# A change to a kernel

A Trainium2 kernel in Tile for eight cores. Each change is traced through the code before it is run; then its result is given, and at the end why.

## The inputs

From the reference program:

~~~python
D_MODEL = 1024
BATCH = 1
SEQ = 1024
DEPTH = 1
A_W = D_MODEL // 2
CONV_A = 31
B_W = D_MODEL // 2
CONV_B = 3
C_HEADS = 8
C_HEAD_DIM = 64
C_W = C_HEADS * C_HEAD_DIM
Q_BLOCK = 128
M_HEADS = 4
M_HEAD_DIM = 64
M_W = M_HEADS * M_HEAD_DIM
MEM_LEN = 256
N_BRANCH = 4
ALPHA = (2.0 * DEPTH) ** 0.25
BETA = (8.0 * DEPTH) ** -0.25
LN_EPS = 1e-5
SPLITS = (
    2 * A_W, A_W,
    B_W, B_W, B_W, B_W,
    C_W, C_W, C_W, C_HEADS, C_W,
    M_W, M_W,
    N_BRANCH * D_MODEL,
)
IN_COLS = sum(SPLITS)
SPLIT_CUTS = tuple(int(c) for c in np.cumsum(SPLITS)[:-1])
kernel_name = 'hybrid_gated_conformer_shortconv_fox_memxattn'
_drawn_inputs = setup_float32
def setup_float32(seed: int = 0) -> dict:
    key = jax.random.key(0)
    ks = jax.random.split(key, 20)
    f32 = jnp.float32
    nrm = lambda k, shape, scale: jax.random.normal(k, shape, f32) * scale
    return {
        'x': nrm(ks[0], (BATCH, SEQ, D_MODEL), 1.0),
        'mem': nrm(ks[1], (BATCH, MEM_LEN, D_MODEL), 1.0),
        'w_in': nrm(ks[2], (DEPTH, D_MODEL, IN_COLS), D_MODEL ** -0.5),
        'b_forget': jax.random.uniform(ks[3], (DEPTH, C_HEADS), f32, 1.0, 5.0),
        'conv_a_w': nrm(ks[4], (DEPTH, CONV_A, A_W), CONV_A ** -0.5),
        'conv_a_b': nrm(ks[5], (DEPTH, A_W), 0.02),
        'ln_a_g': 1.0 + nrm(ks[6], (DEPTH, A_W), 0.05),
        'ln_a_b': nrm(ks[7], (DEPTH, A_W), 0.02),
        'conv_b_w': nrm(ks[8], (DEPTH, CONV_B, B_W), CONV_B ** -0.5),
        'w_kv_mem': nrm(ks[9], (DEPTH, D_MODEL, 2 * M_W), D_MODEL ** -0.5),
        'mem_ln_g': 1.0 + nrm(ks[10], (D_MODEL,), 0.05),
        'mem_ln_b': nrm(ks[11], (D_MODEL,), 0.02),
        'p_a': nrm(ks[12], (DEPTH, A_W, D_MODEL), BETA * A_W ** -0.5),
        'p_b': nrm(ks[13], (DEPTH, B_W, D_MODEL), BETA * B_W ** -0.5),
        'p_c': nrm(ks[14], (DEPTH, C_W, D_MODEL), BETA * C_W ** -0.5),
        'p_m': nrm(ks[15], (DEPTH, M_W, D_MODEL), BETA * M_W ** -0.5),
        'w_out': nrm(ks[16], (DEPTH, D_MODEL, D_MODEL), BETA * D_MODEL ** -0.5),
        'ln_g': 1.0 + nrm(ks[17], (DEPTH, D_MODEL), 0.05),
        'ln_b': nrm(ks[18], (DEPTH, D_MODEL), 0.02),
    }
def setup_float32(seed=0):
    import zlib
    import numpy as np
    out = dict(_drawn_inputs(seed))
    spreads = {}
    factors = {'mem': 5.878,
     'b_forget': 188.16,
     'conv_a_b': 64.0,
     'ln_a_g': 200.0,
     'ln_a_b': 200.0,
     'w_kv_mem': 5.636,
     'mem_ln_g': 8.0,
     'mem_ln_b': 22.44,
     'p_m': 5.514,
     'ln_b': 2.909,
     'conv_a_w': 2.865,
     'conv_b_w': 8.0,
     'p_b': 8.0,
     'p_c': 64.0}
    for name, (base, spread) in spreads.items():
        noise = np.random.default_rng([zlib.crc32(name.encode()), seed]).standard_normal(out[name].shape)
        drawn = base * np.exp(spread * noise) if base else spread * noise
        out[name] = __import__('jax').numpy.asarray(drawn.astype(out[name].dtype))
    for name, factor in factors.items():
        out[name] = (out[name] * factor).astype(out[name].dtype)
    return out
def setup_inputs():
    return {k: jnp.asarray(v).astype(jnp.bfloat16) for k, v in setup_float32(0).items()}
~~~

## The kernel

This version passes the check below.

~~~python
import concourse.bass as bass
from concourse import mybir
BF = mybir.dt.bfloat16
F32 = mybir.dt.float32
ALU = mybir.AluOpType
ACT = mybir.ActivationFunctionType
AX = mybir.AxisListType
ds = bass.ds
GROUPS = [list(range(8))]
ALPHA = 2.0 ** 0.25
EPS = 1e-5
O_AU, O_AV, O_AG = 0, 512, 1024
O_BH, O_BB, O_BC, O_BG = 1536, 2048, 2560, 3072
O_Q, O_K, O_V, O_F, O_CG = 3584, 4096, 4608, 5120, 5128
O_MQ, O_MG, O_G = 5640, 5896, 6152
def input_shard_spec():
    return {}
def kernel(tc, ins, outs):
    nc = tc.nc
    x = ins["x"][0]
    mem = ins["mem"][0]
    w_in = ins["w_in"][0].rearrange("(k p) c -> p k c", p=128)
    out = outs[0][0]
    pid = nc.partition_id()
    c64 = pid * 64
    cp = tc.sbuf_pool(name="const", bufs=1)
    rp = tc.sbuf_pool(name="roll", bufs=2)
    p1 = tc.psum_pool(name="p1", bufs=4)
    p2 = tc.psum_pool(name="p2", bufs=2)
    bp = tc.sbuf_pool(name="big", bufs=9)
    PE_SP = {mybir.EngineType.PE, mybir.EngineType.SP}
    with cp as cp, rp as rp, p1 as p1, p2 as p2, bp as bp, tc.manual_schedule(engines=PE_SP):
        T = lambda shape, dt, name: cp.tile(shape, dt, name=name)
        def big(shape):
            return bp.tile(shape, BF, name="wbig")
        def ps1(dt=F32):
            return p1.tile([128, 512 if dt == F32 else 1024], dt, name="bank")
        def ps2():
            return p2.tile([128, 1024], F32, name="bank2")
        xr = []
        def load_x(lo, hi, srcap):
            for i in range(lo, hi):
                t = rp.tile([128, 1024], BF, name="xr", bufs=8)
                nc.sync.dma_start(out=t[:], in_=srcap[i * 128:(i + 1) * 128, :])
                xr.append(t)
        def wpair(name, o1, o2):
            t = T([128, 8, 128], BF, name)
            nc.sync.dma_start(out=t[:, :, 0:64], in_=w_in[:, :, ds(c64 + o1, 64)])
            nc.sync.dma_start(out=t[:, :, 64:128], in_=w_in[:, :, ds(c64 + o2, 64)])
            return t
        bfg = T([128, 1], BF, "bfg")
        nc.gpsimd.dma_start(
            out=bfg[:], in_=ins["b_forget"][:, ds(pid, 1)].to_broadcast([128, 1])
        )
        rawa = T([32, 128], BF, "rawa")
        rawb = T([4, 128], BF, "rawb")
        nc.vector.memset(rawa[:], 0.0)
        nc.vector.memset(rawb[:], 0.0)
        nc.gpsimd.dma_start(out=rawa[1:32, 0:64], in_=ins["conv_a_w"][0][:, ds(c64, 64)])
        nc.gpsimd.dma_start(out=rawa[0:31, 64:128], in_=ins["conv_a_w"][0][:, ds(c64, 64)])
        nc.gpsimd.dma_start(out=rawb[1:4, 0:64], in_=ins["conv_b_w"][0][:, ds(c64, 64)])
        nc.gpsimd.dma_start(out=rawb[0:3, 64:128], in_=ins["conv_b_w"][0][:, ds(c64, 64)])
        cab16 = T([128, 1], BF, "cab16")
        for h in range(2):
            nc.gpsimd.dma_start(
                out=cab16[64 * h:64 * h + 64, :],
                in_=ins["conv_a_b"][0, ds(c64, 64)].rearrange("(c o) -> c o", o=1),
            )
        lag16 = T([128, 4], BF, "lag16")
        lab16 = T([128, 4], BF, "lab16")
        nc.gpsimd.dma_start(out=lag16[:], in_=ins["ln_a_g"][0].rearrange("(p k) -> p k", k=4))
        nc.gpsimd.dma_start(out=lab16[:], in_=ins["ln_a_b"][0].rearrange("(p k) -> p k", k=4))
        load_x(0, 4, x)
        w_qk = wpair("w_qk", O_Q, O_K)
        load_x(4, 8, x)
        w_vf = T([128, 8, 65], BF, "w_vf")
        nc.sync.dma_start(out=w_vf[:, :, 0:64], in_=w_in[:, :, ds(c64 + O_V, 64)])
        nc.sync.dma_start(out=w_vf[:, :, 64:65], in_=w_in[:, :, ds(pid + O_F, 1)])
        w_a = wpair("w_a", O_AU, O_AV)
        w_cg = wpair("w_cg", O_CG, O_AG)
        w_b1 = wpair("w_b1", O_BC, O_BB)
        w_b2 = wpair("w_b2", O_BH, O_BG)
        xo = T([128, 1024], BF, "xo")
        nc.sync.dma_start(out=xo[:], in_=x[ds(pid * 128, 128), :])
        load_x(0, 2, mem)
        memr = xr[8:]
        w_kv = big([128, 8, 512])
        nc.sync.dma_start(out=w_kv[:], in_=ins["w_kv_mem"][0].rearrange("(k p) c -> p k c", p=128))
        mgb = T([128, 1024], BF, "mgb")
        mbb = T([128, 1024], BF, "mbb")
        nc.sync.dma_start(out=mgb[:], in_=ins["mem_ln_g"][:].unsqueeze(0).to_broadcast([128, 1024]))
        nc.sync.dma_start(out=mbb[:], in_=ins["mem_ln_b"][:].unsqueeze(0).to_broadcast([128, 1024]))
        w_m = big([128, 8, 512])
        nc.sync.dma_start(out=w_m[:], in_=w_in[:, :, O_MQ:O_MQ + 512])
        w_g = []
        for n in (3, 1, 0, 2):
            for h in range(2):
                t = big([128, 8, 512])
                o = O_G + n * 1024 + h * 512
                nc.sync.dma_start(out=t[:], in_=w_in[:, :, o:o + 512])
                w_g.append((n, h, t))
        pw = {}
        for nm, kt in (("p_m", 2), ("p_b", 4), ("p_a", 4), ("p_c", 4)):
            pw[nm] = big([128, kt, 1024])
            pat = "(k p) d -> p k d" if nm == "p_m" else "(p k) d -> p k d"
            nc.sync.dma_start(out=pw[nm][:], in_=ins[nm][0].rearrange(pat, k=kt))
        w_o = [big([128, 4, 1024]) for _ in range(2)]
        for h in range(2):
            nc.sync.dma_start(
                out=w_o[h][:],
                in_=ins["w_out"][0].rearrange("(k p) d -> p k d", p=128)[:, 4 * h:4 * h + 4, :],
            )
        lng = T([128, 1024], BF, "w_qk")
        lnb = T([128, 1024], BF, "w_a")
        nc.sync.dma_start(out=lng[:], in_=ins["ln_g"][0:1, :].to_broadcast([128, 1024]))
        nc.sync.dma_start(out=lnb[:], in_=ins["ln_b"][0:1, :].to_broadcast([128, 1024]))
        ident = T([128, 128], BF, "ident")
        nc.gpsimd.memset(ident[:], 0.0)
        nc.gpsimd.affine_select(out=ident[:], in_=ident[:], compare_op=ALU.not_equal, fill=1.0,
                                base=0, pattern=[[-1, 128]], channel_multiplier=1)
        maskn = T([128, 128], BF, "maskn")
        nc.gpsimd.memset(maskn[:], 0.0)
        nc.gpsimd.affine_select(out=maskn[:], in_=maskn[:], compare_op=ALU.is_ge, fill=-1e30,
                                base=0, pattern=[[-1, 128]], channel_multiplier=1)
        triu = T([128, 128], F32, "triu")
        nc.gpsimd.memset(triu[:], 0.0)
        nc.gpsimd.affine_select(out=triu[:], in_=triu[:], compare_op=ALU.is_gt, fill=1.0,
                                base=0, pattern=[[-1, 128]], channel_multiplier=1)
        onesf = T([128, 128], F32, "onesf")
        nc.gpsimd.memset(onesf[:], 1.0)
        nhalf = T([128, 1], F32, "nhalf")
        nc.gpsimd.memset(nhalf[:], -0.5)
        onesb = T([128, 128], BF, "onesb")
        nc.gpsimd.memset(onesb[:], 1.0)
        rev32 = T([32, 32], BF, "rev32")
        nc.gpsimd.memset(rev32[:], 0.0)
        nc.gpsimd.affine_select(out=rev32[:], in_=rev32[:], compare_op=ALU.not_equal, fill=1.0,
                                base=-31, pattern=[[1, 32]], channel_multiplier=1)
        rev4 = T([4, 4], BF, "rev4")
        nc.gpsimd.memset(rev4[:], 0.0)
        nc.gpsimd.affine_select(out=rev4[:], in_=rev4[:], compare_op=ALU.not_equal, fill=1.0,
                                base=-3, pattern=[[1, 4]], channel_multiplier=1)
        e64 = T([128, 64], BF, "e64")
        nc.vector.tensor_tensor(out=e64[:], in0=ident[:, 0:64], in1=ident[:, 64:128], op=ALU.add)
        cab = T([128, 1], F32, "cab")
        nc.vector.tensor_copy(out=cab[:], in_=cab16[:])
        bff = T([128, 1], F32, "bff")
        nc.vector.tensor_copy(out=bff[:], in_=bfg[:])
        lag = T([128, 4], F32, "lag")
        nc.vector.tensor_scalar(out=lag[:], in0=lag16[:], scalar1=0.5, scalar2=None, op0=ALU.mult)
        lab = T([128, 4], F32, "lab")
        nc.vector.tensor_scalar(out=lab[:], in0=lab16[:], scalar1=0.5, scalar2=None, op0=ALU.mult)
        flip = [0]
        def evac(out_, in_):
            flip[0] ^= 1
            if flip[0]:
                nc.vector.tensor_copy(out=out_, in_=in_)
            else:
                nc.scalar.copy(out=out_, in_=in_)
        def transpose8(dst, src):
            pt = ps1(BF)
            for k in range(8):
                nc.tensor.transpose(pt[:, k * 128:(k + 1) * 128], src[:, k * 128:(k + 1) * 128], ident[:])
            evac(dst, pt[:].rearrange("p (k r) -> p k r", k=8))
        def proj(w, h):
            ps = ps1()
            for k in range(8):
                nc.tensor.matmul(ps[:], lhsT=w[:, k, :], rhs=xT[:, k, h * 512:(h + 1) * 512],
                                 start=(k == 0), stop=(k == 7))
            return ps
        xT = T([128, 8, 1024], BF, "xT")
        qa = T([67, 1024], BF, "qa")
        ka = T([67, 1024], BF, "ka")
        nc.vector.memset(qa[64:67, :], 1.0)
        for h in range(2):
            for i in range(4 * h, 4 * h + 4):
                transpose8(xT[:, :, i * 128:(i + 1) * 128], xr[i])
            ps = proj(w_qk, h)
            sl = slice(h * 512, (h + 1) * 512)
            nc.scalar.mul(out=qa[0:64, sl], in_=ps[0:64, :], mul=0.125)
            nc.vector.tensor_copy(out=ka[0:64, sl], in_=ps[64:128, :])
        v = T([128, 8, 64], BF, "v")
        ft = T([128, 8], F32, "ft")
        for g in range(2):
            ps = ps1()
            for i4 in range(4):
                i = g * 4 + i4
                for k in range(8):
                    nc.tensor.matmul(ps[:, i4 * 65:i4 * 65 + 65], lhsT=xT[:, k, i * 128:(i + 1) * 128],
                                     rhs=w_vf[:, k, :], start=(k == 0), stop=(k == 7))
            pv = ps[:, 0:260].rearrange("p (i c) -> p i c", c=65)
            nc.vector.tensor_copy(out=v[:, g * 4:g * 4 + 4, :], in_=pv[:, :, 0:64])
            nc.vector.tensor_scalar(out=ft[:, g * 4:g * 4 + 4], in0=pv[:, :, 64], scalar1=bff[:],
                                    scalar2=None, op0=ALU.add)
        na = T([128, 8], F32, "na")
        nc.vector.scalar_tensor_tensor(out=na[:], in0=ft[:], scalar=-1.0, in1=ft[:], op0=ALU.mult, op1=ALU.min)
        ef = T([128, 8], F32, "ef")
        nc.scalar.activation(out=ef[:], in_=na[:], func=ACT.Exp)
        l1 = T([128, 8], F32, "l1")
        nc.scalar.activation(out=l1[:], in_=ef[:], func=ACT.Ln, bias=1.0)
        lf = T([128, 8], F32, "lf")
        nc.vector.scalar_tensor_tensor(out=lf[:], in0=ft[:], scalar=0.0, in1=l1[:], op0=ALU.min, op1=ALU.subtract)
        ex = T([128, 9], F32, "ex")
        nc.vector.memset(ex[:, 0:1], 0.0)
        nc.vector.tensor_tensor_scan(out=ex[:, 1:9], data0=onesf[:, 0:8], data1=lf[:], initial=0.0,
                                     op0=ALU.mult, op1=ALU.add)
        def conv_weights(raw, rev, nl, scale, name):
            ps = ps1()
            nc.tensor.matmul(ps[:, 0:nl], lhsT=raw[:], rhs=rev[:], start=True, stop=True)
            val = T([128, nl], BF, name + "v")
            nc.scalar.mul(out=val[:], in_=ps[:, 0:nl], mul=scale)
            wt = T([128, nl, 64], BF, name)
            nc.vector.tensor_tensor(
                out=wt[:],
                in0=val[:].unsqueeze(2).to_broadcast([128, nl, 64]),
                in1=e64[:].unsqueeze(1).to_broadcast([128, nl, 64]),
                op=ALU.mult,
            )
            return wt
        wca = conv_weights(rawa, rev32, 32, 0.5, "wca")
        wcb = conv_weights(rawb, rev4, 4, 1.0, "wcb")
        ha = T([128, 16 + 512], BF, "ha")
        nc.vector.memset(ha[:, 0:16], 0.0)
        def f_a(h):
            ps = proj(w_a, h)
            sg = rp.tile([64, 512], BF, name="sg")
            nc.scalar.activation(out=sg[:], in_=ps[64:128, :], func=ACT.Tanh, scale=0.5)
            for ph in range(2):
                nc.vector.scalar_tensor_tensor(
                    out=ha[64 * ph:64 * ph + 64, 16 + h * 256:16 + h * 256 + 256],
                    in0=sg[:].rearrange("p (t f) -> p t f", f=2)[:, :, ph],
                    scalar=1.0,
                    in1=ps[0:64, :].rearrange("p (t f) -> p t f", f=2)[:, :, ph],
                    op0=ALU.add, op1=ALU.mult)
        send_a = T([64, 8, 2, 128], BF, "send_a")
        send_b = T([64, 8, 2, 128], BF, "send_b")
        gc = T([64, 1024], BF, "gc")
        def f_cg(h):
            ps = proj(w_cg, h)
            th = rp.tile([128, 512], BF, name="th")
            nc.scalar.activation(out=th[:], in_=ps[:], func=ACT.Tanh, scale=0.5)
            nc.vector.scalar_tensor_tensor(out=gc[:, h * 512:(h + 1) * 512], in0=th[0:64, :], scalar=1.0,
                                           in1=ps[0:64, :], op0=ALU.add, op1=ALU.mult)
            nc.vector.scalar_tensor_tensor(
                out=send_a[:, h * 4:h * 4 + 4, 1, :],
                in0=th[64:128, :].rearrange("p (s r) -> p s r", r=128), scalar=1.0,
                in1=ps[64:128, :].rearrange("p (s r) -> p s r", r=128), op0=ALU.add, op1=ALU.mult)
        cva = {}
        def f_conva(part):
            if part == 0:
                cva["ps"] = ps1()
            psa = cva["ps"]
            for s in range(8 * part, 8 * part + 8):
                nc.tensor.matmul(psa[:], lhsT=wca[:, 2 * s:2 * s + 2, :].rearrange("p f c -> p (f c)"),
                                 rhs=ha[:, 16 - s:16 - s + 512], start=(s == 0), stop=(s == 15))
            if part == 1:
                for ph in range(2):
                    nc.scalar.activation(
                        out=send_a[:, :, 0, :].rearrange("p s (t f) -> p s t f", f=2)[:, :, :, ph],
                        in_=psa[64 * ph:64 * ph + 64, :].rearrange("p (s t) -> p s t", s=8),
                        func=ACT.Identity, bias=cab[64 * ph:64 * ph + 64, :])
        recv_a = T([128, 4, 256], BF, "recv_a")
        recv_b = T([128, 4, 256], BF, "recv_b")
        def exchange(recv, send, stream):
            with tc.collective(replica_groups=GROUPS, shared_outs=[recv[:]], sems=1, stream=stream) as cc:
                inc = cc.remote_dma_broadcast_einops(
                    recv[:], send[:].rearrange("p s t r -> p (s t r)"), remote_sem=cc.sems[0],
                    rearrange="R (c k) (S f) -> S (R c) k f", sizes={"k": 4})
                cc.wait_inc(cc.sems[0], inc, acquire=[recv[:]])
        hb = T([128, 16 + 512], BF, "hb")
        gb = T([128, 512], BF, "gb")
        nc.vector.memset(hb[:, 0:16], 0.0)
        bst = {}
        def f_b1(h):
            pA = proj(w_b1, h)
            bcb = rp.tile([128, 512], BF, name="bcb")
            nc.scalar.copy(out=bcb[:], in_=pA[:])
            bst[h] = bcb
        def f_b2(h):
            bcb = bst[h]
            pB = proj(w_b2, h)
            th = rp.tile([128, 512], BF, name="thb")
            nc.scalar.activation(out=th[64:128, :], in_=pB[64:128, :], func=ACT.Tanh, scale=0.5)
            g2 = rp.tile([128, 512], BF, name="g2b")
            nc.vector.scalar_tensor_tensor(out=g2[64:128, :], in0=th[64:128, :], scalar=1.0, in1=pB[64:128, :],
                                           op0=ALU.add, op1=ALU.mult)
            for ph in range(2):
                v2 = lambda a: a.rearrange("p (t f) -> p t f", f=2)[:, :, ph]
                nc.vector.tensor_tensor(out=hb[64 * ph:64 * ph + 64, 16 + h * 256:16 + h * 256 + 256],
                                        in0=v2(bcb[0:64, :]), in1=v2(pB[0:64, :]), op=ALU.mult)
                nc.gpsimd.tensor_tensor(out=gb[64 * ph:64 * ph + 64, h * 256:h * 256 + 256],
                                        in0=v2(bcb[64:128, :]), in1=v2(g2[64:128, :]), op=ALU.mult)
        def f_convb():
            psb = ps1()
            for s in range(2):
                nc.tensor.matmul(psb[:], lhsT=wcb[:, 2 * s:2 * s + 2, :].rearrange("p f c -> p (f c)"),
                                 rhs=hb[:, 16 - s:16 - s + 512], start=(s == 0), stop=(s == 1))
            for ph in range(2):
                nc.vector.tensor_tensor(
                    out=send_b[:, :, 0, :].rearrange("p s (t f) -> p s t f", f=2)[:, :, :, ph],
                    in0=psb[64 * ph:64 * ph + 64, :].rearrange("p (s t) -> p s t", s=8),
                    in1=gb[64 * ph:64 * ph + 64, :].rearrange("p (s t) -> p s t", s=8), op=ALU.mult)
        xTo = T([128, 8, 128], BF, "xTo")
        f_a(0)
        pc = ps1()
        nc.tensor.matmul(pc[:, 0:8], lhsT=triu[:], rhs=lf[:], start=True, stop=False)
        nc.tensor.matmul(pc[:, 0:8], lhsT=onesf[:], rhs=ex[:, 0:8], start=False, stop=True)
        hml = T([128, 8, 3], BF, "hml")
        r1 = T([128, 8], F32, "r1")
        r2 = T([128, 8], F32, "r2")
        nc.vector.tensor_scalar(out=r1[:], in0=pc[:, 0:8], scalar1=-1.0, scalar2=None, op0=ALU.mult)
        nc.vector.tensor_copy(out=hml[:, :, 0], in_=r1[:])
        nc.vector.tensor_tensor(out=r2[:], in0=r1[:], in1=hml[:, :, 0], op=ALU.subtract)
        nc.vector.tensor_copy(out=hml[:, :, 1], in_=r2[:])
        nc.vector.tensor_tensor(out=r1[:], in0=r2[:], in1=hml[:, :, 1], op=ALU.subtract)
        nc.vector.tensor_copy(out=hml[:, :, 2], in_=r1[:])
        f_a(1)
        pr = ps2()
        for j in range(8):
            nc.tensor.matmul(pr[0:3, j * 128:(j + 1) * 128], lhsT=hml[:, j, :], rhs=ident[:], start=True, stop=True)
        nc.vector.tensor_copy(out=ka[64:67, :], in_=pr[0:3, :])
        transpose8(xTo[:], xo)
        def layer_norm_stats(src, mv):
            st = rp.tile([128, 2, 6], F32, name="bnst")
            for h in range(2):
                nc.vector.bn_stats(out=st[:, h, :], in_=src[:, h * 512:(h + 1) * 512])
            nc.vector.bn_aggr(out=mv[:], in_=st[:])
            nc.vector.tensor_scalar(out=mv[:, 1:2], in0=mv[:, 1:2], scalar1=EPS, scalar2=None, op0=ALU.add)
            nc.gpsimd.tensor_tensor(out=mv[:, 1:2], in0=mv[:, 1:2], in1=nhalf[:], op=ALU.pow)
        mnT = T([128, 8, 256], BF, "mnT")
        mns = []
        def mem_ln(t):
            mv = rp.tile([128, 2], F32, name="mv")
            layer_norm_stats(memr[t], mv)
            mf = rp.tile([128, 1024], F32, name="mf", bufs=1)
            mn = rp.tile([128, 1024], BF, name="mn", bufs=2)
            nc.vector.tensor_scalar(out=mf[:], in0=memr[t][:], scalar1=mv[:, 0:1], scalar2=mv[:, 1:2],
                                    op0=ALU.subtract, op1=ALU.mult)
            nc.gpsimd.tensor_tensor(out=mf[:], in0=mf[:], in1=mgb[:], op=ALU.mult)
            nc.gpsimd.tensor_tensor(out=mn[:], in0=mf[:], in1=mbb[:], op=ALU.add)
            mns.append(mn)
        mkT = T([128, 2, 256], F32, "mkT")
        mvv = T([128, 2, 256], BF, "mvv")
        def f_mnt():
            for t in range(2):
                transpose8(mnT[:, :, t * 128:(t + 1) * 128], mns[t])
        def f_mk(j):
            ps = ps1()
            for k in range(8):
                nc.tensor.matmul(ps[:, 0:256], lhsT=w_kv[:, k, j * 128:(j + 1) * 128], rhs=mnT[:, k, :],
                                 start=(k == 0), stop=(k == 7))
            nc.scalar.copy(out=mkT[:, j, :], in_=ps[:, 0:256])
        def f_mv(t):
            ps = ps1()
            for k in range(8):
                nc.tensor.matmul(ps[:, 0:256], lhsT=mnT[:, k, t * 128:(t + 1) * 128], rhs=w_kv[:, k, 256:512],
                                 start=(k == 0), stop=(k == 7))
            nc.scalar.copy(out=mvv[:, t, :], in_=ps[:, 0:256])
        mq = T([128, 2, 128], F32, "mq")
        mgt = T([128, 2, 128], BF, "mgt")
        def f_mq(j):
            ps = ps1()
            for k in range(8):
                nc.tensor.matmul(ps[:, 0:128], lhsT=w_m[:, k, j * 128:(j + 1) * 128], rhs=xTo[:, k, :],
                                 start=(k == 0), stop=(k == 7))
            if j < 2:
                nc.scalar.mul(out=mq[:, j, :], in_=ps[:, 0:128], mul=0.125)
            else:
                th = rp.tile([128, 128], BF, name="thm")
                nc.scalar.activation(out=th[:], in_=ps[:, 0:128], func=ACT.Tanh, scale=0.5)
                nc.vector.scalar_tensor_tensor(out=mgt[:, j - 2, :], in0=th[:], scalar=1.0, in1=ps[:, 0:128],
                                               op0=ALU.add, op1=ALU.mult)
        oN = T([128, 8, 64], BF, "oN")
        S, PB, PT = {}, {}, {}
        def att_s(i):
            n = (i + 1) * 128
            ps = ps2()
            for c0 in range(0, n, 512):
                c1 = min(n, c0 + 512)
                nc.tensor.matmul(ps[:, c0:c1], lhsT=qa[:, i * 128:(i + 1) * 128], rhs=ka[:, c0:c1],
                                 start=True, stop=(c1 < n))
            nc.tensor.matmul(ps[:, n - 128:n], lhsT=ident[:], rhs=maskn[:], start=False, stop=True)
            nm = rp.tile([128, 1], F32, name="nm")
            nc.vector.reduce_max(out=nm[:], in_=ps[:, 0:n], axis=AX.X, negate=True)
            pb = rp.tile([128, 1024], BF, name="pb")
            sm = rp.tile([128, 1], F32, name="sm")
            nc.scalar.activation(out=pb[:, 0:n], in_=ps[:, 0:n], func=ACT.Exp, bias=nm[:], accum_out=sm[:])
            rs = rp.tile([128, 1], F32, name="rs")
            nc.vector.reciprocal(out=rs[:], in_=sm[:])
            PB[i] = (pb, rs)
        def att_t(i):
            n = (i + 1) * 128
            pb = PB[i][0]
            pt = ps1(BF)
            for j in range(i + 1):
                nc.tensor.transpose(pt[:, j * 128:(j + 1) * 128], pb[:, j * 128:(j + 1) * 128], ident[:])
            pbt = rp.tile([128, 1024], BF, name="pbt")
            evac(pbt[:, 0:n], pt[:, 0:n])
            PT[i] = pbt
        def att_v(i):
            pbt, rs = PT[i], PB[i][1]
            po = ps1()
            for j in range(i + 1):
                nc.tensor.matmul(po[:, 0:64], lhsT=pbt[:, j * 128:(j + 1) * 128], rhs=v[:, j, :],
                                 start=(j == 0), stop=(j == i))
            nc.vector.tensor_scalar(out=oN[:, i, :], in0=po[:, 0:64], scalar1=rs[:], scalar2=None, op0=ALU.mult)
        def f_zc():
            pt = ps1(BF)
            for i in range(8):
                nc.tensor.transpose(pt[0:64, i * 128:(i + 1) * 128], oN[:, i, :], ident[:])
            nc.vector.tensor_tensor(out=send_b[:, :, 1, :], in0=pt[0:64, :].rearrange("p (s r) -> p s r", r=128),
                                    in1=gc[:].rearrange("p (s r) -> p s r", r=128), op=ALU.mult)
        gt = T([128, 4, 1024], BF, "gt")
        def f_g(i):
            n, h, w = w_g[i]
            ps = ps1()
            for k in range(8):
                nc.tensor.matmul(ps[:], lhsT=xTo[:, k, :], rhs=w[:, k, :], start=(k == 0), stop=(k == 7))
            nc.scalar.activation(out=gt[:, n, h * 512:(h + 1) * 512], in_=ps[:], func=ACT.Tanh, scale=0.5)
        mem_ln(0)
        mem_ln(1)
        fill = [lambda: f_conva(0), lambda: f_conva(1), lambda: f_cg(0), lambda: f_cg(1), "a",
                lambda: f_b1(0), lambda: f_b2(0), lambda: f_b1(1), lambda: f_b2(1),
                f_mnt, f_convb, lambda: (f_mk(0), f_mk(1)), lambda: (f_mv(0), f_mv(1)),
                lambda: (f_mq(0), f_mq(1)), lambda: (f_mq(2), f_mq(3))] + [(lambda i=i: f_g(i)) for i in range(8)]
        def filler():
            if fill:
                f = fill.pop(0)
                if f == "a":
                    exchange(recv_a, send_a, "a")
                    f = fill.pop(0)
                f()
        att_s(0)
        att_s(1)
        filler()
        for i in range(8):
            att_t(i)
            if i < 6:
                att_s(i + 2)
            filler()
            att_v(i)
            filler()
        f_zc()
        exchange(recv_b, send_b, "b")
        psm = ps2()
        for h in range(4):
            b = 64 * (h % 2)
            sl_ = (h % 2) * 2 + h // 2
            nc.tensor.matmul(psm[:, sl_ * 256:(sl_ + 1) * 256], lhsT=mq[b:b + 64, h // 2, :],
                             rhs=mkT[b:b + 64, h // 2, :], start=True, stop=True)
        mx = T([128, 4], F32, "mx")
        nc.vector.tensor_reduce(out=mx[:], in_=psm[:].rearrange("p (h m) -> p h m", h=4), axis=AX.X, op=ALU.max,
                                negate=True)
        pm = T([128, 4, 256], BF, "pm")
        sm4 = T([128, 4], F32, "sm4")
        for h in range(4):
            nc.scalar.activation(out=pm[:, h, :], in_=psm[:, h * 256:(h + 1) * 256], func=ACT.Exp,
                                 bias=mx[:, h:h + 1], accum_out=sm4[:, h:h + 1])
        rm4 = T([128, 4], F32, "rm4")
        nc.vector.reciprocal(out=rm4[:], in_=sm4[:])
        for h in range(4):
            nc.vector.tensor_scalar(out=pm[:, h, :], in0=pm[:, h, :], scalar1=rm4[:, h:h + 1], scalar2=None,
                                    op0=ALU.mult)
        filler()
        filler()
        pt = ps1(BF)
        for h in range(4):
            for t in range(2):
                o = (h * 2 + t) * 128
                nc.tensor.transpose(pt[:, o:o + 128], pm[:, h, t * 128:(t + 1) * 128], ident[:])
        pmT = T([128, 8, 128], BF, "pmT")
        nc.vector.tensor_copy(out=pmT[:].rearrange("p a b -> p (a b)"), in_=pt[:])
        filler()
        z_m = T([128, 2, 128], BF, "z_m")
        for j in range(2):
            po = ps1()
            for hh in range(2):
                h = 2 * j + hh
                for t in range(2):
                    nc.tensor.matmul(po[64 * hh:64 * hh + 64, 0:128], lhsT=mvv[:, t, h * 64:(h + 1) * 64],
                                     rhs=pmT[:, (hh * 2 + j) * 2 + t, :], start=(t == 0), stop=(t == 1))
            nc.vector.tensor_tensor(out=z_m[:, j, :], in0=po[:, 0:128], in1=mgt[:, j, :], op=ALU.mult)
        filler()
        yv = recv_a[:, :, 0:128]
        agv = recv_a[:, :, 128:256]
        bc4 = lambda a: a.unsqueeze(1).to_broadcast([128, 4, 128])
        ps = ps1()
        for k in range(4):
            nc.tensor.matmul(ps[:, 0:128], lhsT=onesb[:], rhs=yv[:, k, :], start=(k == 0), stop=(k == 3))
        mu = T([128, 128], F32, "mu")
        nc.vector.tensor_scalar(out=mu[:], in0=ps[:, 0:128], scalar1=1.0 / 512, scalar2=None, op0=ALU.mult)
        yc = T([128, 4, 128], F32, "qa")
        nc.vector.tensor_tensor(out=yc[:], in0=yv, in1=bc4(mu[:]), op=ALU.subtract)
        sq = T([128, 4, 128], BF, "sq")
        nc.scalar.activation(out=sq[:], in_=yc[:], func=ACT.Square)
        filler()
        ps = ps1()
        for k in range(4):
            nc.tensor.matmul(ps[:, 0:1], lhsT=sq[:, k, :], rhs=onesb[:, 0:1], start=(k == 0), stop=(k == 3))
        rsc = T([128, 1], F32, "rsc")
        nc.vector.tensor_scalar(out=rsc[:], in0=ps[:, 0:1], scalar1=1.0 / 512, scalar2=EPS, op0=ALU.mult, op1=ALU.add)
        nc.gpsimd.tensor_tensor(out=rsc[:], in0=rsc[:], in1=nhalf[:], op=ALU.pow)
        dg = T([128, 128], F32, "dg")
        nc.vector.tensor_scalar(out=dg[:], in0=ident[:], scalar1=rsc[:], scalar2=None, op0=ALU.mult)
        filler()
        filler()
        ps = ps1()
        nc.tensor.matmul(ps[:, 0:128], lhsT=onesf[:], rhs=dg[:], start=True, stop=True)
        rstd = ps[:, 0:128]
        u = T([128, 4, 128], F32, "ka")
        nc.vector.tensor_tensor(out=u[:], in0=yc[:], in1=bc4(rstd), op=ALU.mult)
        ut = T([128, 4, 128], BF, "ut")
        uh = T([128, 4, 128], BF, "uh")
        for k in range(4):
            nc.scalar.activation(out=ut[:, k, :], in_=u[:, k, :], func=ACT.Tanh, bias=lab[:, k:k + 1],
                                 scale=lag[:, k:k + 1])
            nc.vector.tensor_scalar(out=uh[:, k, :], in0=u[:, k, :], scalar1=lag[:, k:k + 1],
                                    scalar2=lab[:, k:k + 1], op0=ALU.mult, op1=ALU.add)
        za = T([128, 4, 128], BF, "za")
        nc.vector.scalar_tensor_tensor(out=za[:], in0=ut[:], scalar=1.0, in1=uh[:], op0=ALU.add, op1=ALU.mult)
        nc.vector.tensor_tensor(out=za[:], in0=za[:], in1=agv, op=ALU.mult)
        while fill:
            filler()
        acc = rp.tile([128, 1024], F32, name="mf", bufs=1)
        mg = T([128, 1024], BF, "w_b1")
        def branch(n, z, kt, p, first=False, last=False):
            for h in range(2):
                sl = slice(h * 512, (h + 1) * 512)
                ps = ps1()
                for k in range(kt):
                    nc.tensor.matmul(ps[:], lhsT=z[:, k, :], rhs=p[:, k, sl], start=(k == 0), stop=(k == kt - 1))
                if first:
                    nc.vector.scalar_tensor_tensor(out=acc[:, sl], in0=gt[:, n, sl], scalar=1.0, in1=ps[:],
                                                   op0=ALU.add, op1=ALU.mult)
                else:
                    tmp = rp.tile([128, 512], F32, name="xr", bufs=8)
                    nc.vector.scalar_tensor_tensor(out=tmp[:], in0=gt[:, n, sl], scalar=1.0, in1=ps[:],
                                                   op0=ALU.add, op1=ALU.mult)
                    nc.vector.tensor_tensor(out=(mg if last else acc)[:, sl], in0=acc[:, sl], in1=tmp[:], op=ALU.add)
        xs = T([128, 1024], F32, "wca")
        nc.vector.tensor_scalar(out=xs[:], in0=xo[:], scalar1=ALPHA, scalar2=None, op0=ALU.mult)
        zbv = recv_b[:, :, 0:128]
        zcv = recv_b[:, :, 128:256]
        branch(3, z_m[:], 2, pw["p_m"], first=True)
        branch(1, zbv, 4, pw["p_b"])
        branch(0, za[:], 4, pw["p_a"])
        branch(2, zcv, 4, pw["p_c"], last=True)
        mT = T([128, 8, 128], BF, "w_cg")
        pt = ps1(BF)
        for k in range(8):
            nc.tensor.transpose(pt[:, k * 128:(k + 1) * 128], mg[:, k * 128:(k + 1) * 128], ident[:])
        nc.vector.tensor_copy(out=mT[:].rearrange("p a b -> p (a b)"), in_=pt[:])
        rr = xs
        for h in range(2):
            sl = slice(h * 512, (h + 1) * 512)
            ps = ps1()
            for k in range(8):
                nc.tensor.matmul(ps[:], lhsT=mT[:, k, :], rhs=w_o[k // 4][:, k % 4, sl], start=(k == 0), stop=(k == 7))
            nc.vector.scalar_tensor_tensor(out=rr[:, sl], in0=ps[:], scalar=0.25, in1=xs[:, sl],
                                           op0=ALU.mult, op1=ALU.add)
        mv = rp.tile([128, 2], F32, name="mv")
        layer_norm_stats(rr, mv)
        nc.vector.tensor_scalar(out=rr[:], in0=rr[:], scalar1=mv[:, 0:1], scalar2=mv[:, 1:2],
                                op0=ALU.subtract, op1=ALU.mult)
        nc.vector.tensor_tensor(out=rr[:], in0=rr[:], in1=lng[:], op=ALU.mult)
        fin = T([128, 1024], BF, "w_b2")
        nc.vector.tensor_tensor(out=fin[:], in0=rr[:], in1=lnb[:], op=ALU.add)
        allr = cp.tile([128, 8, 1024], BF, name="xT")
        with tc.collective(replica_groups=GROUPS, shared_outs=[allr[:]], sems=1) as cc:
            inc = cc.remote_dma_broadcast_einops(allr[:], fin[:], remote_sem=cc.sems[0], repeat="R p f -> S p R f")
            cc.wait_inc(cc.sems[0], inc, acquire=[allr[:]])
        nc.sync.dma_start(out=out.rearrange("(r p) d -> p r d", p=128), in_=allr[:])
~~~

## The check

Each version is built for the chip and then run in the instruction-level simulator with its race detector on. The run must end, and the outputs must be finite and agree with the reference within bounds. A version can fail by a data race, a semaphore race, a deadlock, NaN or inf, wrong values, a read of memory that it has not written, or a refusal by the build. The simulator fills memory that was never written with NaN and refuses most reads of bytes that still belong to an earlier tile. Tile gives a tile its slot at its first write; tiles of one tag take their slots in the order in which the code first writes them, while other ready work may be reordered; a deadlock over slots is found when the kernel is built. The race detector takes semaphore waits and drains, with what follows from them, as order. Queue order serves between TensorE's matmuls and transposes, except in the row-tile case below; on another engine it does not order a compute instruction's write after an earlier compute instruction's read, whatever the distance. It also counts as data races, when nothing orders them, two engines on one PSUM bank and 32-partition quadrant, reads included; two matmuls from different row tiles of one tiling mode into one bank and quadrant; and two Pool instructions in which different Q7 cores both read or both write the same 16 partitions, the cores being counted from each operand's start partition. A wait on an engine's compute instruction covers its earlier compute instructions. Most reads of SBUF or PSUM bytes last written under another tensor's name are refused, padding included.

## Change 1, to the kernel above

~~~diff
--- before.py
+++ after.py
@@ -21,15 +21,13 @@
     mem = ins["mem"][0]
     w_in = ins["w_in"][0].rearrange("(k p) c -> p k c", p=128)
     out = outs[0][0]
-    pid = nc.partition_id()
-    c64 = pid * 64
     cp = tc.sbuf_pool(name="const", bufs=1)
     rp = tc.sbuf_pool(name="roll", bufs=2)
     p1 = tc.psum_pool(name="p1", bufs=4)
     p2 = tc.psum_pool(name="p2", bufs=2)
     bp = tc.sbuf_pool(name="big", bufs=9)
-    PE_SP = {mybir.EngineType.PE, mybir.EngineType.SP}
-    with cp as cp, rp as rp, p1 as p1, p2 as p2, bp as bp, tc.manual_schedule(engines=PE_SP):
+    ORD = {mybir.EngineType.PE, mybir.EngineType.SP, mybir.EngineType.DVE, mybir.EngineType.Activation}
+    with cp as cp, rp as rp, p1 as p1, p2 as p2, bp as bp, tc.manual_schedule(engines=ORD):
         T = lambda shape, dt, name: cp.tile(shape, dt, name=name)
         def big(shape):
             return bp.tile(shape, BF, name="wbig")
@@ -48,34 +46,14 @@
             nc.sync.dma_start(out=t[:, :, 0:64], in_=w_in[:, :, ds(c64 + o1, 64)])
             nc.sync.dma_start(out=t[:, :, 64:128], in_=w_in[:, :, ds(c64 + o2, 64)])
             return t
-        bfg = T([128, 1], BF, "bfg")
-        nc.gpsimd.dma_start(
-            out=bfg[:], in_=ins["b_forget"][:, ds(pid, 1)].to_broadcast([128, 1])
-        )
-        rawa = T([32, 128], BF, "rawa")
-        rawb = T([4, 128], BF, "rawb")
-        nc.vector.memset(rawa[:], 0.0)
-        nc.vector.memset(rawb[:], 0.0)
-        nc.gpsimd.dma_start(out=rawa[1:32, 0:64], in_=ins["conv_a_w"][0][:, ds(c64, 64)])
-        nc.gpsimd.dma_start(out=rawa[0:31, 64:128], in_=ins["conv_a_w"][0][:, ds(c64, 64)])
-        nc.gpsimd.dma_start(out=rawb[1:4, 0:64], in_=ins["conv_b_w"][0][:, ds(c64, 64)])
-        nc.gpsimd.dma_start(out=rawb[0:3, 64:128], in_=ins["conv_b_w"][0][:, ds(c64, 64)])
-        cab16 = T([128, 1], BF, "cab16")
-        for h in range(2):
-            nc.gpsimd.dma_start(
-                out=cab16[64 * h:64 * h + 64, :],
-                in_=ins["conv_a_b"][0, ds(c64, 64)].rearrange("(c o) -> c o", o=1),
-            )
-        lag16 = T([128, 4], BF, "lag16")
-        lab16 = T([128, 4], BF, "lab16")
-        nc.gpsimd.dma_start(out=lag16[:], in_=ins["ln_a_g"][0].rearrange("(p k) -> p k", k=4))
-        nc.gpsimd.dma_start(out=lab16[:], in_=ins["ln_a_b"][0].rearrange("(p k) -> p k", k=4))
         load_x(0, 4, x)
+        pid = nc.sync.partition_id()
+        c64 = pid * 64
         w_qk = wpair("w_qk", O_Q, O_K)
-        load_x(4, 8, x)
         w_vf = T([128, 8, 65], BF, "w_vf")
         nc.sync.dma_start(out=w_vf[:, :, 0:64], in_=w_in[:, :, ds(c64 + O_V, 64)])
         nc.sync.dma_start(out=w_vf[:, :, 64:65], in_=w_in[:, :, ds(pid + O_F, 1)])
+        load_x(4, 8, x)
         w_a = wpair("w_a", O_AU, O_AV)
         w_cg = wpair("w_cg", O_CG, O_AG)
         w_b1 = wpair("w_b1", O_BC, O_BB)
@@ -140,6 +118,81 @@
         nc.gpsimd.memset(rev4[:], 0.0)
         nc.gpsimd.affine_select(out=rev4[:], in_=rev4[:], compare_op=ALU.not_equal, fill=1.0,
                                 base=-3, pattern=[[1, 4]], channel_multiplier=1)
+        gpid = nc.gpsimd.partition_id()
+        gc64 = gpid * 64
+        bfg = T([128, 1], BF, "bfg")
+        nc.gpsimd.dma_start(
+            out=bfg[:], in_=ins["b_forget"][:, ds(gpid, 1)].to_broadcast([128, 1])
+        )
+        rawa = T([32, 128], BF, "rawa")
+        rawb = T([4, 128], BF, "rawb")
+        nc.gpsimd.memset(rawa[:], 0.0)
+        nc.gpsimd.memset(rawb[:], 0.0)
+        nc.gpsimd.dma_start(out=rawa[1:32, 0:64], in_=ins["conv_a_w"][0][:, ds(gc64, 64)])
+        nc.gpsimd.dma_start(out=rawa[0:31, 64:128], in_=ins["conv_a_w"][0][:, ds(gc64, 64)])
+        nc.gpsimd.dma_start(out=rawb[1:4, 0:64], in_=ins["conv_b_w"][0][:, ds(gc64, 64)])
+        nc.gpsimd.dma_start(out=rawb[0:3, 64:128], in_=ins["conv_b_w"][0][:, ds(gc64, 64)])
+        cab16 = T([128, 1], BF, "cab16")
+        for h in range(2):
+            nc.gpsimd.dma_start(
+                out=cab16[64 * h:64 * h + 64, :],
+                in_=ins["conv_a_b"][0, ds(gc64, 64)].rearrange("(c o) -> c o", o=1),
+            )
+        lag16 = T([128, 4], BF, "lag16")
+        lab16 = T([128, 4], BF, "lab16")
+        nc.gpsimd.dma_start(out=lag16[:], in_=ins["ln_a_g"][0].rearrange("(p k) -> p k", k=4))
+        nc.gpsimd.dma_start(out=lab16[:], in_=ins["ln_a_b"][0].rearrange("(p k) -> p k", k=4))
+        wz = T([128, 512], BF, "pm")
+        nc.vector.memset(wz[:], 0.0)
+        lnw = T([128, 1], F32, "lnw")
+        nc.vector.memset(lnw[:], 1.0)
+        nc.scalar.activation(out=lnw[:], in_=lnw[:], func=ACT.Ln)
+        pw0 = ps2()
+        for _ in range(8):
+            nc.tensor.matmul(pw0[:, 0:512], lhsT=wz[:, 0:128], rhs=wz[:], start=True, stop=True)
+        flip = [0]
+        def evac(out_, in_):
+            flip[0] += 1
+            if flip[0] % 5 in (1, 3, 0):
+                nc.vector.tensor_copy(out=out_, in_=in_)
+            else:
+                nc.scalar.copy(out=out_, in_=in_)
+        def transpose8(dst, src):
+            pt = ps1(BF)
+            for k in range(8):
+                nc.tensor.transpose(pt[:, k * 128:(k + 1) * 128], src[:, k * 128:(k + 1) * 128], ident[:])
+            evac(dst, pt[:].rearrange("p (k r) -> p k r", k=8))
+        def proj(w, h):
+            ps = ps1()
+            for k in range(8):
+                nc.tensor.matmul(ps[:], lhsT=w[:, k, :], rhs=xT[:, k, h * 512:(h + 1) * 512],
+                                 start=(k == 0), stop=(k == 7))
+            return ps
+        xT = T([128, 8, 1024], BF, "xT")
+        qa = T([67, 1024], BF, "qa")
+        ka = T([67, 1024], BF, "ka")
+        nc.gpsimd.memset(qa[64:67, :], 1.0)
+        v = T([128, 8, 64], BF, "v")
+        ft = T([128, 8], F32, "ft")
+        def f_qk(h):
+            ps = proj(w_qk, h)
+            sl = slice(h * 512, (h + 1) * 512)
+            nc.scalar.mul(out=qa[0:64, sl], in_=ps[0:64, :], mul=0.125)
+            nc.vector.tensor_copy(out=ka[0:64, sl], in_=ps[64:128, :])
+        def f_vf(g):
+            ps = ps1()
+            for i4 in range(4):
+                i = g * 4 + i4
+                for k in range(8):
+                    nc.tensor.matmul(ps[:, i4 * 65:i4 * 65 + 65], lhsT=xT[:, k, i * 128:(i + 1) * 128],
+                                     rhs=w_vf[:, k, :], start=(k == 0), stop=(k == 7))
+            pv = ps[:, 0:260].rearrange("p (i c) -> p i c", c=65)
+            nc.vector.tensor_scalar(out=ft[:, g * 4:g * 4 + 4], in0=pv[:, :, 64], scalar1=bff[:],
+                                    scalar2=None, op0=ALU.add)
+            nc.vector.tensor_copy(out=v[:, g * 4:g * 4 + 4, :], in_=pv[:, :, 0:64])
+        for i in range(4):
+            transpose8(xT[:, :, i * 128:(i + 1) * 128], xr[i])
+        f_qk(0)
         e64 = T([128, 64], BF, "e64")
         nc.vector.tensor_tensor(out=e64[:], in0=ident[:, 0:64], in1=ident[:, 64:128], op=ALU.add)
         cab = T([128, 1], F32, "cab")
@@ -150,48 +203,26 @@
         nc.vector.tensor_scalar(out=lag[:], in0=lag16[:], scalar1=0.5, scalar2=None, op0=ALU.mult)
         lab = T([128, 4], F32, "lab")
         nc.vector.tensor_scalar(out=lab[:], in0=lab16[:], scalar1=0.5, scalar2=None, op0=ALU.mult)
-        flip = [0]
-        def evac(out_, in_):
-            flip[0] ^= 1
-            if flip[0]:
-                nc.vector.tensor_copy(out=out_, in_=in_)
-            else:
-                nc.scalar.copy(out=out_, in_=in_)
-        def transpose8(dst, src):
-            pt = ps1(BF)
-            for k in range(8):
-                nc.tensor.transpose(pt[:, k * 128:(k + 1) * 128], src[:, k * 128:(k + 1) * 128], ident[:])
-            evac(dst, pt[:].rearrange("p (k r) -> p k r", k=8))
-        def proj(w, h):
-            ps = ps1()
-            for k in range(8):
-                nc.tensor.matmul(ps[:], lhsT=w[:, k, :], rhs=xT[:, k, h * 512:(h + 1) * 512],
-                                 start=(k == 0), stop=(k == 7))
-            return ps
-        xT = T([128, 8, 1024], BF, "xT")
-        qa = T([67, 1024], BF, "qa")
-        ka = T([67, 1024], BF, "ka")
-        nc.vector.memset(qa[64:67, :], 1.0)
-        for h in range(2):
-            for i in range(4 * h, 4 * h + 4):
-                transpose8(xT[:, :, i * 128:(i + 1) * 128], xr[i])
-            ps = proj(w_qk, h)
-            sl = slice(h * 512, (h + 1) * 512)
-            nc.scalar.mul(out=qa[0:64, sl], in_=ps[0:64, :], mul=0.125)
-            nc.vector.tensor_copy(out=ka[0:64, sl], in_=ps[64:128, :])
-        v = T([128, 8, 64], BF, "v")
-        ft = T([128, 8], F32, "ft")
-        for g in range(2):
-            ps = ps1()
-            for i4 in range(4):
-                i = g * 4 + i4
-                for k in range(8):
-                    nc.tensor.matmul(ps[:, i4 * 65:i4 * 65 + 65], lhsT=xT[:, k, i * 128:(i + 1) * 128],
-                                     rhs=w_vf[:, k, :], start=(k == 0), stop=(k == 7))
-            pv = ps[:, 0:260].rearrange("p (i c) -> p i c", c=65)
-            nc.vector.tensor_copy(out=v[:, g * 4:g * 4 + 4, :], in_=pv[:, :, 0:64])
-            nc.vector.tensor_scalar(out=ft[:, g * 4:g * 4 + 4], in0=pv[:, :, 64], scalar1=bff[:],
-                                    scalar2=None, op0=ALU.add)
+        f_vf(0)
+        for i in range(4, 8):
+            transpose8(xT[:, :, i * 128:(i + 1) * 128], xr[i])
+        f_vf(1)
+        f_qk(1)
+        def conv_weights(raw, rev, nl, scale, name):
+            ps = ps1()
+            nc.tensor.matmul(ps[:, 0:nl], lhsT=raw[:], rhs=rev[:], start=True, stop=True)
+            val = T([128, nl], BF, name + "v")
+            nc.vector.tensor_scalar(out=val[:], in0=ps[:, 0:nl], scalar1=scale, scalar2=None, op0=ALU.mult)
+            wt = T([128, nl, 64], BF, name)
+            nc.gpsimd.tensor_tensor(
+                out=wt[:],
+                in0=val[:].unsqueeze(2).to_broadcast([128, nl, 64]),
+                in1=e64[:].unsqueeze(1).to_broadcast([128, nl, 64]),
+                op=ALU.mult,
+            )
+            return wt
+        wca = conv_weights(rawa, rev32, 32, 0.5, "wca")
+        wcb = conv_weights(rawb, rev4, 4, 1.0, "wcb")
         na = T([128, 8], F32, "na")
         nc.vector.scalar_tensor_tensor(out=na[:], in0=ft[:], scalar=-1.0, in1=ft[:], op0=ALU.mult, op1=ALU.min)
         ef = T([128, 8], F32, "ef")
@@ -204,23 +235,8 @@
         nc.vector.memset(ex[:, 0:1], 0.0)
         nc.vector.tensor_tensor_scan(out=ex[:, 1:9], data0=onesf[:, 0:8], data1=lf[:], initial=0.0,
                                      op0=ALU.mult, op1=ALU.add)
-        def conv_weights(raw, rev, nl, scale, name):
-            ps = ps1()
-            nc.tensor.matmul(ps[:, 0:nl], lhsT=raw[:], rhs=rev[:], start=True, stop=True)
-            val = T([128, nl], BF, name + "v")
-            nc.scalar.mul(out=val[:], in_=ps[:, 0:nl], mul=scale)
-            wt = T([128, nl, 64], BF, name)
-            nc.vector.tensor_tensor(
-                out=wt[:],
-                in0=val[:].unsqueeze(2).to_broadcast([128, nl, 64]),
-                in1=e64[:].unsqueeze(1).to_broadcast([128, nl, 64]),
-                op=ALU.mult,
-            )
-            return wt
-        wca = conv_weights(rawa, rev32, 32, 0.5, "wca")
-        wcb = conv_weights(rawb, rev4, 4, 1.0, "wcb")
         ha = T([128, 16 + 512], BF, "ha")
-        nc.vector.memset(ha[:, 0:16], 0.0)
+        nc.gpsimd.memset(ha[:, 0:16], 0.0)
         def f_a(h):
             ps = proj(w_a, h)
             sg = rp.tile([64, 512], BF, name="sg")
@@ -269,7 +285,7 @@
                 cc.wait_inc(cc.sems[0], inc, acquire=[recv[:]])
         hb = T([128, 16 + 512], BF, "hb")
         gb = T([128, 512], BF, "gb")
-        nc.vector.memset(hb[:, 0:16], 0.0)
+        nc.gpsimd.memset(hb[:, 0:16], 0.0)
         bst = {}
         def f_b1(h):
             pA = proj(w_b1, h)
@@ -417,12 +433,11 @@
             for k in range(8):
                 nc.tensor.matmul(ps[:], lhsT=xTo[:, k, :], rhs=w[:, k, :], start=(k == 0), stop=(k == 7))
             nc.scalar.activation(out=gt[:, n, h * 512:(h + 1) * 512], in_=ps[:], func=ACT.Tanh, scale=0.5)
-        mem_ln(0)
-        mem_ln(1)
         fill = [lambda: f_conva(0), lambda: f_conva(1), lambda: f_cg(0), lambda: f_cg(1), "a",
-                lambda: f_b1(0), lambda: f_b2(0), lambda: f_b1(1), lambda: f_b2(1),
-                f_mnt, f_convb, lambda: (f_mk(0), f_mk(1)), lambda: (f_mv(0), f_mv(1)),
-                lambda: (f_mq(0), f_mq(1)), lambda: (f_mq(2), f_mq(3))] + [(lambda i=i: f_g(i)) for i in range(8)]
+                lambda: f_b1(0), lambda: f_b2(0), f_mnt, lambda: (f_mk(0), f_mk(1)), lambda: (f_mv(0), f_mv(1)),
+                lambda: (f_mq(0), f_mq(1)), lambda: (f_mq(2), f_mq(3)),
+                lambda: f_b1(1), lambda: f_b2(1), f_convb
+                ] + [(lambda i=i: f_g(i)) for i in range(8)]
         def filler():
             if fill:
                 f = fill.pop(0)
@@ -434,6 +449,8 @@
         att_s(1)
         filler()
         for i in range(8):
+            if i in (0, 1):
+                mem_ln(i)
             att_t(i)
             if i < 6:
                 att_s(i + 2)
@@ -536,7 +553,8 @@
                     tmp = rp.tile([128, 512], F32, name="xr", bufs=8)
                     nc.vector.scalar_tensor_tensor(out=tmp[:], in0=gt[:, n, sl], scalar=1.0, in1=ps[:],
                                                    op0=ALU.add, op1=ALU.mult)
-                    nc.vector.tensor_tensor(out=(mg if last else acc)[:, sl], in0=acc[:, sl], in1=tmp[:], op=ALU.add)
+                    eng = nc.vector if last else nc.gpsimd
+                    eng.tensor_tensor(out=(mg if last else acc)[:, sl], in0=acc[:, sl], in1=tmp[:], op=ALU.add)
         xs = T([128, 1024], F32, "wca")
         nc.vector.tensor_scalar(out=xs[:], in0=xo[:], scalar1=ALPHA, scalar2=None, op0=ALU.mult)
         zbv = recv_b[:, :, 0:128]
~~~

### Trace

1. Hunks in order.
 - `pid`/`c64` leave the top; the manual-schedule set `ORD` gains DVE and Activation.
 - The small gpsimd loads move down; `pid = nc.sync.partition_id()` comes after `load_x(0, 4, x)`; `w_vf` loads before `load_x(4, 8, x)`.
 - New `gpid`/`gc64`. `rawa`/`rawb` memsets go to Pool. New `wz` (tag "pm"), `lnw`, `pw0` (tag "bank2") with 8 matmuls. `evac` uses a 5-cycle. `f_qk` and `f_vf` replace two loops.
 - `e64`, `cab`, `bff`, `lag`, `lab` now follow `f_qk(0)`; `f_vf` and `f_qk(1)` are reordered.
 - `conv_weights` moves up; `val` goes to DVE and `wt` to Pool.
 - `ha`/`hb` edge memsets go to Pool.
 - The `fill` list is reordered; `mem_ln(i)` moves into the attention loop.
 - In `branch`, the accumulate goes to Pool except for the last branch.

2. Names. `wpair` reads `c64` when called; its first call, `w_qk`, follows `c64 = pid * 64`. The later `xo` load uses `pid` on the sync queue. The Pool loads use `gpid` and `gc64` only. No old use of `pid` remains on another engine in the printed code.

3. Moved writers. `rawa` is memset whole on Pool, then two DMAs overwrite parts, and the matmul in `conv_weights` comes later. These are tracked tile dependencies on one tensor, and Tile makes their semaphores. `bff` is written from `bfg` before `f_vf(0)`, its first reader. `e64` is written before `conv_weights` reads it, and `rev32`/`rev4` are built earlier still. `qa[64:67, :]` is set by Pool before `att_s(0)`.

4. New tiles. `wz` is [128, 512] bf16, 1024 bytes, under "pm" with one slot. `pm` later is [128, 4, 256], 2048 bytes, and sets the slot size already. The eight warm-up matmuls are the last readers of `wz`; `pm` is written after the attention loop, all four heads before its reads. `pw0` takes one of two "bank2" slots and is never read, so it is released after the matmuls. PSUM stays at 4 + 2·2 = 8 banks. `lnw` is memset to 1.0 and Ln gives 0, finite. `lnw` adds only a few bytes.

5. Operand legality. Pool's `wt` reads `val` and `e64`, both SBUF; `val` is now read out of PSUM by DVE, which may. In `branch`, Pool adds `acc` and `tmp`, both SBUF; the PSUM operand stays with `nc.vector.scalar_tensor_tensor`. The Trainium skill's PSUM page bars only Pool from PSUM, and no changed Pool line has a PSUM operand.

6. Fill order. The call before the loop pops `f_conva(0)`; i=0 pops `f_conva(1)`, `f_cg(0)`; i=1 pops `f_cg(1)`, then "a" with `f_b1(0)`; i=2 pops `f_b2(0)`, `f_mnt`. `mem_ln(0)` and `mem_ln(1)` have run at i=0 and 1, so `mns` holds two entries by then. The exchange of `send_a` follows both `f_cg` halves and `f_conva(1)`. `f_convb` comes after `f_b2(1)` and is popped long before `exchange(recv_b, ...)`: it is entry 14 of the functions, and 17 pops happen through the loop. These orders hold.

7. `mf` has one slot. `mem_ln(1)` writes it on DVE after two Pool reads of the first `mf`. Does DVE then wait for something behind it? Those Pool instructions need `mv`, `mgb` and `mbb`, none produced by a later DVE instruction. That wait ends.

8. The wider question is the first hunk: DVE must now issue in code order. Does any DVE instruction need a slot that a later DVE instruction frees? The pool is `tc.sbuf_pool(name="roll", bufs=2)`. In `att_s` the tiles `nm`, `pb`, `sm`, `rs` take the default two slots.
 - `nm(i)`: its last reader is the Exp inside `att_s(i)`. Free before `att_s(i+2)`.
 - `sm(i)`: its last reader is the reciprocal in `att_s(i)`. Free likewise.
 - `pb(i)`: its last reader is `att_t(i)`, which stands before `att_s(i + 2)`. Free.
 - `rs(i)`: written by `nc.vector.reciprocal(out=rs[:], in_=sm[:])` and read by `att_v(i)` through `scalar1=rs[:]`.

9. Run `rs` by hand. Before the loop, `att_s(0)` and `att_s(1)` write `rs(0)` and `rs(1)`: both slots taken. At i=0 the code does `mem_ln(0)`, `att_t(0)`, `att_s(2)`, `filler()`, `att_v(0)`. `att_s(2)` contains the first write of `rs(2)`, a DVE reciprocal. A slot opens only when `rs(0)` is released, and its last accessor is the DVE `tensor_scalar` into `oN[:, 0, :]` in `att_v(0)`. That instruction stands after the reciprocal of `rs(2)`, with the filler's work between.

10. Could `rs(1)` open instead? It is read by `att_v(1)`, at i=1, further on. Could the reciprocal be issued late? In the version before, yes: `PE_SP` left DVE free, so the scheduler could put `att_v(0)`'s multiply ahead of the reciprocal, and PE's own order had no need of `rs`. With `mybir.EngineType.DVE` in `ORD` the two DVE instructions keep code order. So the reciprocal waits for the slot, the slot waits for the multiply, and the multiply waits behind the reciprocal. The middle trips (i=3: `rs(5)` against `rs(3)`) have the same cycle; at i=6 and 7 there is no `att_s`. No hunk gives `rs` more slots or moves `att_v` before `att_s`.

11. Remaining rolled tiles under the new order, briefly. `pbt(i)` is read by `att_v(i)` before `att_t(i+2)` writes its slot: free. `bcb` from `f_b1(0)` is last read in `f_b2(0)`, and only two exist. `sg` and `th` are consumed inside their own function. `tmp` under "xr" has eight slots, read at once. Only `rs` closes a cycle.

12. Weighing: names, operands, fill order and space show no fault in the printed lines. The `rs` cycle does not depend on timing: two slots, a third writer ahead of the first slot's reader on one in-order engine. It is met while the slots are assigned in the build, before any run could show a race or a value. The forecast is a deadlock over the `rs` slots.

Verdict before the run: it deadlocks (chance of passing: 4 in 100).

### Result

The version deadlocked.

~~~text
concourse.bass_interp.DeadlockException: Deadlock detected!
Tile xT_1257 (needed by I-1259, InstRemoteDMABroadcastHostgenTriggerAnt from kernel.py::587) is waiting for a slot of tag 'xT' (without tag= or offset=, a tile's tag is its name) of pool 'const' (bufs=1); all of that tag's slots are held by xT_257.
Tile rs_597 (needed by I-598, InstReciprocal from kernel.py::405) is waiting for a slot of tag 'rs' (without tag= or offset=, a tile's tag is its name) of pool 'roll' (bufs=2); all of that tag's slots are held by rs_552, rs_562.
Tile wbig_175 (needed by I-176, InstDMACopy from kernel.py::78) is waiting for a slot of tag 'wbig' (without tag= or offset=, a tile's tag is its name) of pool 'big' (bufs=9); all of that tag's slots are held by wbig_153, wbig_159, wbig_161, wbig_163, wbig_165, wbig_167, wbig_169, wbig_171, wbig_173.
If the tiles on a line above must be live at the same time, raise bufs= for their tag or give some of them another tag.
Core 0, ins I-178, InstDMACopy from kernel.py::84 deadlocked waiting for instruction I-176, InstDMACopy from kernel.py::78 to start in instruction I-178
Core 0, ins I-180, InstDMACopy from kernel.py::84 deadlocked waiting for instruction I-178, InstDMACopy from kernel.py::84 to start in instruction I-180
Core 0, ins I-182, InstDMACopy from kernel.py::84 deadlocked waiting for instruction I-180, InstDMACopy from kernel.py::84 to start in instruction I-182
Core 0, ins I-187, InstDMACopy from kernel.py::87 deadlocked waiting for instruction I-184, InstDMACopy from kernel.py::84 to start in instruction I-187
Core 0, ins I-188, InstDMACopy from kernel.py::87 deadlocked waiting for instruction I-187, InstDMACopy from kernel.py::87 to start in instruction I-188
Core 0, ins I-191, InstDMACopy from kernel.py::93 deadlocked waiting for instruction I-188, InstDMACopy from kernel.py::87 to start in instruction I-191
[cut]
~~~

## Trying a fix

Steps 9 and 10 found it: rs_597 is rs(2), needed by reciprocal I-598, while rs_552 and rs_562 are rs(0) and rs(1), holding both slots. Three values are live across att_s(i + 2) before att_v(i), so `rs` needs three slots; DVE keeps its new order.

~~~diff
--- before.py
+++ after.py
@@ -402,5 +402,5 @@
             sm = rp.tile([128, 1], F32, name="sm")
             nc.scalar.activation(out=pb[:, 0:n], in_=ps[:, 0:n], func=ACT.Exp, bias=nm[:], accum_out=sm[:])
-            rs = rp.tile([128, 1], F32, name="rs")
+            rs = rp.tile([128, 1], F32, name="rs", bufs=3)
             nc.vector.reciprocal(out=rs[:], in_=sm[:])
             PB[i] = (pb, rs)
~~~

With three slots `rs(2)` is written while `rs(0)` and `rs(1)` live, and `rs(3)` takes the slot that att_v(0) frees, so the cycle is gone through i=5. One small slot more is no space risk. The xT and wbig lines follow from the stall. What remains is a race that the deadlock hid, foremost in work moved to Pool, such as the memset of `qa[64:67, :]` beside full-height memsets. Passing is likelier than not. Chance of passing: 72 in 100.

The patched version passed the check.

The pass confirms that a third `rs` slot lets the build finish, and the run then met neither a race nor a wrong value; the patched version was not run on a chip. The patch cures the fault for the check. DVE keeps its code order and no hunk of the change is undone, so it gives up nothing but one small slot. The memset of `qa[64:67, :]` on Pool, feared in the forecast, drew no complaint in this run.

## Why change 1 failed

The rule is that an engine named in `tc.manual_schedule(engines=ORD)` keeps code order, so a tile's first write there must not wait for a slot whose release needs an instruction that stands later on the same engine, be it the last reader itself, as here, or work on which that reader depends. It follows from that line together with the message. In the passing kernel `PE_SP` left the Vector engine out, and `att_v(0)`'s multiply could go ahead of the reciprocal.

On a chip. The build stops while the instructions are being ordered, so no program exists and nothing reaches a chip.

The trace in hindsight. Steps 8 to 10 decided it, and they hold.

Step 5 is false where it says that the PSUM page bars only Pool from PSUM: that page bars DMA as well, and lets TensorE write PSUM but not read it. No changed line gives a DMA a PSUM operand, so the step's conclusion stands. Step 6 is loose where it says that `f_convb` is popped "long before" `exchange(recv_b, ...)`: as the 14th function it goes at i=6, first call, three pops before the loop's end. Its order holds.

The patched version's pass settles the doubts over `mf`, `pbt` and the moved loads for the simulator.

To carry over. When a change puts another engine under `tc.manual_schedule`, check each rotating tag whose tiles are first written on that engine. Where a tile's last use stands on that engine, or depends on its work, count the tiles of the tag, that one included, that the code writes before that use or that work and that must be live at the same time; the count must not exceed `bufs`.
